# A change to a kernel

A Trainium2 kernel in Tile. Each change is traced through the code before it is run; then its result is given, and at the end why.

## The inputs

From the reference program:

~~~python
D_MODEL = 1024
BATCH = 1
SEQ = 1024
DEPTH = 1
MEM_LEN = 256
M_HEADS = 4
M_DQK = 128
M_DV = 256
CHUNK = 128
CONV_K = 4
D_HEADS = 8
D_HD = 64
D_DV = 2 * D_HD
Q_BLOCK = 128
C_HEADS = 4
C_DQK = 128
C_DV = 256
D_FF = 4 * D_MODEL
N_BRANCH = 3
EPS = 1e-6
M_QK_W = M_HEADS * M_DQK
M_V_W = M_HEADS * M_DV
D_Q_W = D_HEADS * 2 * D_HD
D_V_W = D_HEADS * D_DV
C_Q_W = C_HEADS * C_DQK
C_V_W = C_HEADS * C_DV
IN_SPLIT_SIZES = (M_QK_W, M_QK_W, M_V_W, M_HEADS, M_HEADS, M_V_W, D_Q_W, D_Q_W, D_V_W, C_Q_W)
IN_COLS = sum(IN_SPLIT_SIZES)
kernel_name = 'hybrid_mlstm_diffattn_memxattn_block'
_drawn_inputs = setup_inputs
def setup_inputs(seed: int = 0) -> dict:
    key = jax.random.key(seed)
    ks = iter(jax.random.split(key, 40))
    def nrm(shape, scale):
        return scale * jax.random.normal(next(ks), shape, jnp.float32)
    def gain(shape):
        return 1.0 + nrm(shape, 0.02)
    L = DEPTH
    return {
        'x': nrm((BATCH, SEQ, D_MODEL), 1.0),
        'mem': nrm((BATCH, MEM_LEN, D_MODEL), 1.0),
        'norm_mix_g': gain((L, D_MODEL)),
        'w_in': nrm((L, D_MODEL, IN_COLS), D_MODEL ** -0.5),
        'b_igate': nrm((L, M_HEADS), 0.1),
        'b_fgate': jnp.linspace(3.0, 6.0, M_HEADS, dtype=jnp.float32)[None, :] + nrm((L, M_HEADS), 0.1),
        'conv_w': nrm((L, CONV_K, 2 * M_QK_W), CONV_K ** -0.5),
        'conv_b': nrm((L, 2 * M_QK_W), 0.02),
        'm_norm_g': gain((L, M_V_W)),
        'dq_norm_g': gain((L, D_HD)),
        'dk_norm_g': gain((L, D_HD)),
        'lam_q1': nrm((L, D_HD), 0.1),
        'lam_k1': nrm((L, D_HD), 0.1),
        'lam_q2': nrm((L, D_HD), 0.1),
        'lam_k2': nrm((L, D_HD), 0.1),
        'subln_g': gain((L, D_DV)),
        'cq_norm_g': gain((L, C_DQK)),
        'ck_norm_g': gain((L, C_DQK)),
        'mem_norm_g': gain((L, D_MODEL)),
        'w_mem_kv': nrm((L, D_MODEL, C_Q_W + C_V_W), D_MODEL ** -0.5),
        'w_gate': nrm((L, D_MODEL, N_BRANCH * D_MODEL), D_MODEL ** -0.5),
        'b_gate': nrm((L, N_BRANCH * D_MODEL), 0.02),
        'w_proj_m': nrm((L, M_V_W, D_MODEL), M_V_W ** -0.5),
        'w_proj_d': nrm((L, D_V_W, D_MODEL), D_V_W ** -0.5),
        'w_proj_c': nrm((L, C_V_W, D_MODEL), C_V_W ** -0.5),
        'w_out': nrm((L, D_MODEL, D_MODEL), D_MODEL ** -0.5),
        'norm_mlp_g': gain((L, D_MODEL)),
        'w_up': nrm((L, D_MODEL, D_FF), D_MODEL ** -0.5),
        'w_down': nrm((L, D_FF, D_MODEL), D_FF ** -0.5),
    }
def setup_inputs(seed=0):
    import zlib
    import numpy as np
    out = dict(_drawn_inputs(seed))
    spreads = {}
    factors = {'norm_mix_g': 2.979,
     'b_igate': 64.0,
     'conv_b': 61.391,
     'm_norm_g': 46.861,
     'dq_norm_g': 6.212,
     'dk_norm_g': 6.11,
     'lam_k2': 3.673,
     'subln_g': 34.201,
     'cq_norm_g': 8.0,
     'ck_norm_g': 8.0,
     'mem_norm_g': 8.0,
     'b_gate': 8.0,
     'norm_mlp_g': 8.98}
    for name, (base, spread) in spreads.items():
        noise = np.random.default_rng([zlib.crc32(name.encode()), seed]).standard_normal(out[name].shape)
        drawn = base * np.exp(spread * noise) if base else spread * noise
        out[name] = __import__('jax').numpy.asarray(drawn.astype(out[name].dtype))
    for name, factor in factors.items():
        out[name] = (out[name] * factor).astype(out[name].dtype)
    return out
~~~

## The kernel

This version passes the check below. Parts that the changes do not touch are left out, as marked.

~~~python
import math
from contextlib import ExitStack
import numpy as np
import concourse.bass as bass
import concourse.tile as tile
from concourse import mybir
from concourse.masks import make_identity
F32 = mybir.dt.float32
F32R = mybir.dt.float32r
AF = mybir.ActivationFunctionType
ALU = mybir.AluOpType
AX = mybir.AxisListType
PSUM = bass.MemoryType.PSUM
P = 128
# ... lines 15 to 25 left out
class Banks:
    def __init__(self, enter, name):
        self.pools = [enter(name=f"{name}{i}", bufs=1, space=PSUM) for i in range(8)]
    def tile(self, shape, dt, tag, name):
        return self.pools[int(tag[-1])].tile(shape, dt, tag=tag, name=name)
class Ring:
    def __init__(self, pools, again=0):
        self.pools, self.i, self.again = pools, -1, again
    def tile(self, *a, **k):
        if self.i == self.again - 1:
            self.i, self.again = -1, 0
        self.i += 1
        return self.pools[self.i % len(self.pools)].tile(*a, **k)
# ... lines 39 to 46 left out
class Layer:
    def __init__(self, tc, a, out):
        self.tc, self.nc, self.a, self.out = tc, tc.nc, a, out
        self.V, self.A = InOrder(tc, tc.nc.vector), tc.nc.scalar
        self.n = 0
    def name(self, s):
        self.n += 1
        return f"{s}_{self.n}"
# ... lines 55 to 87 left out
    def load_w(self, src, n, kper):
# ... lines 89 to 91 left out
        for k0 in range(0, nk, kper):
# ... lines 93 to 96 left out
            for i in range(kper):
                out.append((t[:, 0, i * n : (i + 1) * n], t[:, 1, i * n : (i + 1) * n]))
# ... lines 99 to 177 left out
    def mem_kv(self, pool, tmp, xs):
# ... lines 179 to 218 left out
        for g in range(2):
            w = self.load_w(a["wkv"][1 + g], 512, 2)
            yield
# ... lines 222 to 259 left out
    def branch_c(self, pool):
        nc, a = self.nc, self.a
        V = nc.vector
# ... lines 263 to 265 left out
        def stream():
            for t in range(NT):
                ps = self.mm_tile()
                for k in range(NK):
                    s = slice(t * P, (t + 1) * P)
                    self.mm3(ps, (self.hT[:, k, 0, s], self.hT[:, k, 1, s]), w[k], k == 0, k == NK - 1)
                    if k < NK - 1:
                        yield
# ... lines 274 to 281 left out
                yield
            for _ in range(64):
                next(self.gates)
                yield
        def turn(t):
# ... lines 287 to 291 left out
            Q[t].append(qT)
# ... lines 293 to 338 left out
        add = lambda p, f, *x: items.append((p, lambda: f(*x)))
# ... lines 340 to 352 left out
    def gate_load(self, pool=None):
# ... lines 354 to 363 left out
        self.gw.append((t[:, 0], t[:, 1]))
        self.gate_n = n + 1
    def gate_steps(self, runs):
# ... lines 367 to 369 left out
        for run in runs:
            for r in range(run):
# ... lines 372 to 374 left out
                for q in range(4):
# ... lines 376 to 380 left out
                    for k in range(NK):
# ... lines 382 to 385 left out
                        if k < NK - 1:
                            yield
# ... lines 388 to 390 left out
                    yield
# ... lines 392 to 401 left out
    def m_gates(self, pool, gi, gf):
        nc = self.nc
        V = nc.vector
# ... lines 405 to 423 left out
        V.scalar_tensor_tensor(out=s, in0=s, scalar=2.0, in1=u, op0=ALU.mult, op1=ALU.mult)
        V.scalar_tensor_tensor(out=s, in0=f_, scalar=0.0, in1=s, op0=ALU.min, op1=ALU.subtract)
        V.memset(z, 0.0)
        V.tensor_tensor_scan(b, s, z, 0.0, op0=ALU.add, op1=ALU.add)
        V.tensor_sub(aa, i_, b)
        V.tensor_tensor_scan(ca, aa, aa, NEG, op0=ALU.max, op1=ALU.max)
# ... lines 430 to 432 left out
        yield
# ... lines 434 to 442 left out
        yield
# ... lines 444 to 466 left out
        yield
# ... lines 468 to 474 left out
    def branch_m(self, pool, gp, tail, gnext):
        nc, a = self.nc, self.a
        V, G = nc.vector, nc.gpsimd
# ... lines 478 to 490 left out
        def pieces():
            while src:
                d, hd, s, n = src.pop(0)
                d[hd] = []
                for k in range(0, NK, 2):
                    raw = self.rp.tile([P, 528], F32, tag="raw", name=self.name("raw"))
                    nc.sync.dma_start(raw[:, 0 : 2 * n].rearrange("p (k n) -> p k n", k=2), s[:, k : k + 2, :])
                    for i in range(2):
                        t = self.wp.tile([P, 2, 264], F32R, tag="w", name=self.name("w"))
                        self.split(t[:, 0, 0:n], t[:, 1, 0:n], raw[:, i * n : (i + 1) * n])
                        d[hd].append((t[:, 0, 0:n], t[:, 1, 0:n]))
                        yield
# ... lines 503 to 506 left out
        def v_tile(hd, t):
            w, n = wv[hd], 264 if hd == 3 else 256
            ps = self.mm_tile(n)
            for k in range(NK):
                s = slice(t * P, (t + 1) * P)
                self.mm3(ps, (self.hT[:, k, 0, s], self.hT[:, k, 1, s]), w[k], k == 0, k == NK - 1)
                if k < NK - 1:
                    yield
# ... lines 515 to 519 left out
            yield
        def f_tile(w, m, hf, use):
            ps = self.mm_tile()
            s, c = slice(hf * 512, (hf + 1) * 512), slice(m * P, (m + 1) * P)
            for k in range(NK):
                self.mm3(ps, (w[k][0][:, c], w[k][1][:, c]), (self.hT[:, k, 0, s], self.hT[:, k, 1, s]), k == 0, k == NK - 1)
                if k < NK - 1:
                    yield
            use(ps)
            yield
        def conv(hd, hf, j, ps):
# ... lines 531 to 537 left out
            h["pre"].append(x)
# ... lines 539 to 549 left out
            h["cv"].append(c)
# ... lines 551 to 662 left out
        def ogate(hd, hf, ps):
            t_ = pool.tile([P, 512], F32, tag="tho", name=self.name("tho"))
            nc.scalar.activation(t_, ps, AF.Tanh, scale=0.5)
            H[hd, hf]["tho"].append(t_)
        filler = self.gates
        def stream():
            for t in range(NT):
                yield from v_tile(3, t)
            for n in range(8):
                hd, hf = heads[n // 2], n % 2
                H[hd, hf] = {"pre": [], "cv": [], "tho": []}
                for j in range(2):
                    yield from f_tile(wqk[hd], j, hf, lambda ps: conv(hd, hf, j, ps))
                if hd != 3:
                    for i in range(4):
                        yield from v_tile(hd, hf * 4 + i)
                for m in range(2):
                    yield from f_tile(wo[hd], m, hf, lambda ps: ogate(hd, hf, ps))
                if n == 0:
                    for _ in range(32):
                        next(filler)
                        yield
            for i in range(tail * 32):
# ... lines 686 to 688 left out
                yield
# ... lines 690 to 694 left out
        add = lambda p, f, *x: items.append((p, lambda: f(*x)))
# ... lines 696 to 705 left out
        add(96, src.append, (wqk, -1, None, 0)) if False else None
# ... lines 707 to 718 left out
        for n in range(8):
            hd, hf = heads[n // 2], n % 2
            e = Epos[n]
            late = n == 0
# ... lines 723 to 739 left out
    def d_gemm(self, pool, kv, done):
        nc = self.nc
        V = nc.vector
        late = []
        def prep(raws, rr, vh):
# ... lines 745 to 762 left out
            def k_():
# ... lines 764 to 768 left out
                kv.append((qT, kk[:, 0], kk[:, 1], vh, rr))
# ... lines 770 to 788 left out
        yield
        for j in range(16):
# ... lines 791 to 795 left out
            for i in range(4):
                t = hf * 4 + i
                ps = self.mm_tile(384)
                for k in range(NK):
# ... lines 800 to 810 left out
                    while late and late[0][0] <= i * NK + k:
                        late.pop(0)[1]()
                    if k < NK - 1:
                        yield True
# ... lines 815 to 820 left out
                vh.append(v)
                V.tensor_reduce(rr[:, i], scr.rearrange("p (a d) -> p a d", a=4), axis=AX.X, op=ALU.add)
                raws.append(rw)
                yield True
            rl = rr.rearrange("p a b -> p (a b)")
            self.rsqrt_mean(rl, rl, 64, 16)
            late = prep(raws, rr, vh)
            assert j < 4 or done[0] >= (j // 2 - 1) * 8
        for n in range(NK * 4):
            next(self.gates)
            while late and late[0][0] <= n:
                late.pop(0)[1]()
            yield True
    def branch_d(self, pool, sums, gemm, kv, done):
        nc = self.nc
        V = nc.vector
# ... lines 837 to 875 left out
        def combine(s):
            n = (s % 8 + 1) * P
            pe, t8 = info[s]
            V.reciprocal(t8[:, 6:8], t8[:, 4:6])
            V.scalar_tensor_tensor(
                out=t8[:, 7:8], in0=t8[:, 7:8], scalar=t8[:, 4:5], in1=self.nlam, op0=ALU.mult, op1=ALU.mult
            )
            V.scalar_tensor_tensor(
                out=pe[0][:, 0:n], in0=pe[1][:, 0:n], scalar=t8[:, 7:8], in1=pe[0][:, 0:n], op0=ALU.mult, op1=ALU.add
            )
        def turn(s, h2):
# ... lines 887 to 896 left out
            info[s].append(aT)
# ... lines 898 to 921 left out
        def norm(hh, part):
            o = oS[hh]
            if part == 0:
# ... lines 925 to 930 left out
            if part == 1:
                V.tensor_mul(o, o, info["so"].unsqueeze(2).broadcast_to([P, 4, P]))
            if part == 2:
# ... lines 934 to 939 left out
        for n in range(60):
            fill(1)
            if n % 4 == 3:
                next(sums, None)
        for s in range(NS + 4):
# ... lines 945 to 967 left out
            if s < NS:
                fill(1)
                combine(s)
# ... lines 971 to 976 left out
    def h_sums(self, pool):
        nc, V, G = self.nc, self.nc.vector, self.nc.gpsimd
        for kp in range(4):
            b, ts = [], []
            for k in range(2):
                t = pool.tile([P, D], F32, tag=("dpe0", "daT")[kp % 2], name=self.name("hb"))
                V.tensor_add(t, f32(self.hT[:, 2 * kp + k, 0]), f32(self.hT[:, 2 * kp + k, 1]))
                b += [t[:, 0:512], t[:, 512:]]
                ts.append(t)
                yield
            V.tensor_sub(b[1], b[0], b[1])
            G.tensor_sub(b[0], b[2], b[0])
            yield
            V.tensor_sub(b[2], b[2], b[1])
            V.tensor_sub(b[3], b[3], b[2])
            for k in range(2):
                nc.sync.dma_start(self.hcd[kp, k], ts[k])
            yield
    def wino_gates(self, base):
        nc, V, A, G = self.nc, self.nc.vector, self.nc.scalar, self.nc.gpsimd
        one = lambda name, bufs=1: base.enter_context(tc.tile_pool(name=name, bufs=bufs, reuse_waits="tile"))
        tc = self.tc
        gtp, ev, x3, x6 = one("fgt", 2), one("fev", 2), one("fx3"), one("fx6")
        x5, x4, r0, r1, r2 = one("fx5"), one("fx4"), one("fr0"), one("fr1"), one("fr2")
        rr = Ring([r2, r1, r0])
# ... lines 1002 to 1016 left out
        def wsp():
            n = len(W)
            if n < 56:
# ... lines 1020 to 1023 left out
                W.append(t)
                if j == 6:
                    load(2 * u + 3 + kk)
        def x_(q, kp, i):
            if q >= 3:
                return X[q][:, kp, i]
            k, hf = divmod(q + 1, 2)
            return self.hT[:, 2 * kp + k, i, hf * 512 : hf * 512 + 512]
# ... lines 1032 to 1043 left out
        for u in range(4):
# ... lines 1045 to 1049 left out
            for j, (l, q) in enumerate(self.PROD):
                ps = self.mm_tile()
                for kp in range(4):
                    w = W[u * 14 + 2 * j + kp // 2]
                    c = slice(kp % 2 * P, kp % 2 * P + P)
                    self.mm3(ps, (w[:, 0, c], w[:, 1, c]), (x_(q, kp, 0), x_(q, kp, 1)), kp == 0, kp == 3)
                    if kp % 2:
# ... lines 1057 to 1076 left out
                    out(0, u2)
        self.pinned = False
    PROD = ((0, 0), (1, 2), (4, 4), (5, 5), (2, 6), (3, 3), (6, 1))
    def wino_t(self, b, V):
        G = self.nc.gpsimd
        t = self.xtp.tile([P, 4, 512], F32, tag="xt", name=self.name("xts"))
        V.tensor_sub(t[:, 0], b[:, 0], b[:, 1])
        G.tensor_sub(t[:, 2], b[:, 2], b[:, 0])
        V.tensor_sub(t[:, 1], b[:, 2], t[:, 0])
        V.tensor_sub(t[:, 3], b[:, 3], t[:, 1])
        return t
    def wino_x(self, kp, load):
        b = load(kp)
        t = self.wino_t(b, self.nc.vector)
        xo = self.xop[kp].tile([P, 7, 2, 512], F32R, tag="xo", name=self.name("xo"))
        self.split(xo[:, 0:3, 0], xo[:, 0:3, 1], b[:, 1:4])
        self.split(xo[:, 3:7, 0], xo[:, 3:7, 1], t)
        return xo
    def wino_s(self, r):
        G = self.nc.gpsimd
        G.tensor_add(r[:, 4], r[:, 0], r[:, 3])
        G.tensor_sub(r[:, 5], r[:, 4], r[:, 1])
        G.tensor_sub(r[:, 6], r[:, 1], r[:, 0])
        G.tensor_sub(r[:, 7], r[:, 2], r[:, 5])
    def wino_steps(self, srcs, wrp, wop, lead):
        raws, W = [], []
        def raw():
            n = len(raws)
            if n < len(srcs):
                r = wrp.tile([P, 8, P], F32, tag="wraw", name=self.name("wraw"))
                self.nc.sync.dma_start(r[:, 0:4], srcs[n])
                self.wino_s(r)
                raws.append(r)
        def wsp(n, split=self.split2, more=True):
            m = len(W)
            if m < len(srcs) and m <= n + lead:
                wo = wop.tile([P, 7, 2, P], F32R, tag="wo", name=self.name("wo"))
                split(wo[:, :, 0], wo[:, :, 1], raws[m][:, 1:8])
                W.append(wo)
            if more:
                raw()
        return raw, wsp, W
    def wino(self, ws, load, use, first, parts):
        V, A = self.V, self.A
        self.pinned = True
        runs = [(0, (0, 1)), (1, (0, 1, 2, 3)), (0, (2, 3))] + [(u, (0, 1, 2, 3)) for u in range(2, len(ws))]
        raw, wsp, W = self.wino_steps([ws[u][:, kp] for u, kps in runs for kp in kps], self.wrp, self.wop, 3)
        X = {}
        raw()
        wsp(0, self.split)
        X[0] = self.wino_x(0, load)
        wsp(0, self.split)
        X[1] = self.wino_x(1, load)
        X[2] = self.wino_x(2, load)
        raw()
        wsp(0, self.split)
        tl = lambda n: self.ev.tile([P, 512], F32, tag=n, name=self.name(n))
        def combine(ms, psum):
            m1, m2, m6, m7, m4, m5, m3 = ms
            u2, c11, u3, c21 = m1, m2, m7, m4
            if psum:
                u2, c11, u3, c21 = (tl(n) for n in ("u2", "c11", "u3", "c21"))
                A.copy(u2, m1)
            V.tensor_add(c11, u2, m2)
            V.tensor_add(u2, u2, m6)
            V.tensor_add(u3, u2, m7)
            V.tensor_add(c21, u3, m4)
            V.tensor_add(u3, u3, m5)
            V.tensor_add(u2, u2, m5)
            V.tensor_add(u2, u2, m3)
            return u2, c11, u3, c21
        todo = {}
        n = -1
        for r, (u, kps) in enumerate(runs):
            bank = lambda j: f"p{(7 * r + j + 4) % 8}"
            ps = [self.pw.tile([P, 512], F32, tag=bank(j), name=self.name(f"p{j}")) for j in range(7)]
            for kp in kps:
                n += 1
                if n == 2:
                    X[3] = self.wino_x(3, load)
# ... lines 1157 to 1163 stand in the diff
                    for f in todo.pop(n, []):
                        next(f)
            if r == 0:
                part = parts()
                for t, m in zip(part, ps):
                    A.copy(t, m)
                wsp(n)
            elif r == 2:
                for t, m in zip(part, ps):
# ... lines 1173 to 1184 stand in the diff
                g = use(u, cs)
                if r == 1:
                    late = g
                else:
                    for f in todo.pop(n, []):
                        next(f)
                    next(g)
                    todo.setdefault(n + 1, []).append(g)
        for g in sum(todo.values(), []):
            next(g)
        self.nwino = len(runs)
        self.pinned = False
    def k_tiles(self, pool, rawp, src):
        out = []
        for k in range(NK):
            raw = rawp.tile([P, D], F32, tag="kraw", name=self.name("kraw"))
            self.nc.sync.dma_start(raw, src[k])
            t = pool.tile([P, 2, D], F32R, tag="kt", name=self.name("kt"))
            self.split(t[:, 0], t[:, 1], raw)
            out.append(t)
        return out
    def group(self, w, x, use, outer):
        q4 = [(m, hf) for m in range(2) for hf in range(2)]
        def step(ps, m, hf, k):
            c = slice(m * P, (m + 1) * P)
            self.mm3(ps, (w[k][0][:, c], w[k][1][:, c]), (x(k, 0, hf), x(k, 1, hf)), k == 0, k == NK - 1)
        if outer:
            ps = [self.mm_tile() for _ in q4]
            for k in range(NK):
                for p, (m, hf) in zip(ps, q4):
                    step(p, m, hf, k)
            for p, (m, hf) in zip(ps, q4):
                use(m, hf, p)
        else:
            for m, hf in q4:
                p = self.mm_tile()
                for k in range(NK):
                    step(p, m, hf, k)
                use(m, hf, p)
    def tail(self):
        tc, nc, a = self.tc, self.nc, self.a
        V, G = nc.vector, nc.gpsimd
# ... lines 1227 to 1233 stand in the diff
        with ExitStack() as c0:
            E = lambda *x, **k: c0.enter_context(tc.tile_pool(*x, **k))
            one = E(name="tone", bufs=1)
            ones = one.tile([P, P], F32, name="ones")
            G.memset(ones, 1.0)
            rb = one.tile([P, D], F32, name="rb2")
            sp = E(name="ssq", bufs=1)
            ssq = sp.tile([P, D], F32, tag="ssq", name="ssq")
            self.gl = E(name="gl", bufs=2)
            with ExitStack() as c1:
                E = lambda *x, **k: c1.enter_context(tc.tile_pool(*x, **k))
                self.pmm, self.kmm, self.nmm = Banks(E, "pmm2"), 8, 3
                if True:
                    mtp = E(name="mtp", bufs=1)
                    mlp = E(name="mlp", bufs=16)
                    op = E(name="op", bufs=2)
                    hole = E(name="hole", bufs=1).tile([P, 7 * 256], F32, name="hole")
                    V.memset(hole[:, 0:1], 0.0)
                    ysp = Ring([E(name=f"ys{i}", bufs=1) for i in range(9)][::-1])
# ... lines 1253 to 1258 stand in the diff
                        ys = self.k_tiles(ysp, rawp, self.yd[b])
                        for g in range(4):
                            def merge(m, hf, ps):
                                ft = g * 2 + m
                                t = fetch(self.gdr, b * 8 + ft, hf)
                                if bi == 0:
                                    mg[ft, hf] = mlp.tile([P, 512], F32, tag="ml", name=self.name("mg"))
                                o = mg[ft, hf] if bi == 0 else t
                                V.scalar_tensor_tensor(out=o, in0=t, scalar=1.0, in1=ps, op0=ALU.add, op1=ALU.mult)
                                if bi == 1:
                                    G.tensor_add(mg[ft, hf], mg[ft, hf], t)
                                if bi == 2:
                                    V.tensor_add(t, mg[ft, hf], t)
                                    lo[ft, hf] = mlp.tile([P, 512], F32R, tag="ml", name=self.name("ml"))
                                    self.split(hi[ft][hf], lo[ft, hf], t)
                            w = self.load_w(a[("wpm", "wpd", "wpc")[b]][g], 256, 4)
                            self.group(w, lambda k, i, hf: cut(ys[k], i, hf), merge, g == 0)
                    for g in range(4):
                        def res(m, hf, ps):
                            f = g * 2 + m
                            s = slice(hf * 512, (hf + 1) * 512)
                            x = fetch(a["xT"], f, hf)
                            V.scalar_tensor_tensor(out=x, in0=ps, scalar=0.5, in1=x, op0=ALU.mult, op1=ALU.add)
                            nc.sync.dma_start(half(self.x1d, f, hf), x)
                            if f == 0:
                                nc.scalar.activation(ssq[:, s], x, AF.Square)
                            else:
                                q = op.tile([P, 512], F32, tag="sq", name=self.name("sq"))
                                nc.scalar.activation(q, x, AF.Square)
                                G.tensor_add(ssq[:, s], ssq[:, s], q)
                            h = op.tile([P, 512], F32, tag="h2", name=self.name("h2"))
                            nc.scalar.activation(h, x, AF.Copy, scale=self.vec[:, R_MLP + f : R_MLP + f + 1])
                            nc.sync.dma_start(half(self.h2d, f, hf), h)
                        w = self.load_w(a["wout"][g], 256, 4)
                        self.group(w, lambda k, i, hf: lo[k, hf] if i else hi[k][hf], res, g == 0)
            self.pw = Banks(lambda *x, **k: c9.enter_context(tc.tile_pool(*x, **k)), "pw")
            with ExitStack() as c1:
                E = lambda *x, **k: c1.enter_context(tc.tile_pool(*x, **k))
                one_ = lambda n: E(name=n, bufs=1)
                xo2, xo3, wr2, wr3, self.ev, wop1, self.xtp, self.xrp, xo0, xo1, wr0, wr1 = (
                    one_(n)
                    for n in ("xo2", "xo3", "wr2", "wr3", "ev", "wop1", "xtp", "xrp", "xo0", "xo1", "wr0", "wr1")
                )
                wop2 = [one_(f"wop2{i}") for i in range(3)]
                self.xop = (xo0, xo1, xo2, xo3)
                self.wrp, self.wop = Ring([wr0, wr1, wr2, wr3], 2), Ring([wop1, *wop2])
                dp, ap = one_("dgp"), one_("prt")
                def load(kp):
                    b = self.xrp.tile([P, 4, 512], F32, tag="xr", name=self.name("xr"))
                    nc.sync.dma_start(
                        b.rearrange("p (k h) n -> p k (h n)", k=2),
                        self.h2d[2 * kp : 2 * kp + 2].rearrange("k p n -> p k n"),
                    )
                    return b
                def use_up(u, cs):
                    b = self.xrp.tile([P, 4, 512], F32, tag="xr", name=self.name("rq"))
                    for i in (1, 3, 2, 0):
                        hf = i % 2
                        self.V.tensor_mul(cs[i], cs[i], rb[:, hf * 512 : (hf + 1) * 512])
                        self.A.activation(cs[i], cs[i], AF.Relu)
                        self.A.activation(b[:, i], cs[i], AF.Square)
                    self.A.dma_start(self.rd[u, :, 0:3], b[:, 1:4])
                    yield
                    t = self.wino_t(b, self.V)
                    nc.sync.dma_start(self.rd[u, :, 3:7], t)
                    yield
                def rstd():
                    bank = yield
                    ps = self.pw.tile([P, 512], F32, tag=bank, name=self.name("px"))
                    for t in range(NT):
                        self.mm(ps[:, t : t + 1], ssq[:, t * P : (t + 1) * P], ones[:, 0:1], start=True, stop=True)
                    st = dp.tile([P, NT], F32, tag="st", name="st2")
                    V.tensor_copy(st, ps[:, 0:NT])
                    self.rsqrt_mean(st, st, D, NT)
                    bank = yield
                    dg = dp.tile([P, NT, P], F32, tag="dg", name="dg")
                    for t in range(NT):
                        V.tensor_scalar_mul(dg[:, t], self.ident, st[:, t : t + 1])
                    for hf in range(2):
                        bank = yield
                        ps = self.pw.tile([P, 512], F32, tag=bank, name=self.name("px"))
                        for i in range(4):
                            self.mm(ps[:, i * P : (i + 1) * P], ones, dg[:, hf * 4 + i], start=True, stop=True)
                        nc.scalar.copy(rb[:, hf * 512 : (hf + 1) * 512], ps)
                    yield
                rs = rstd()
                next(rs)
                def parts():
                    t = [ap.tile([P, 512], F32, name=f"pt{i}") for i in range(3)]
                    t += [self.gl.tile([P, 512], F32, tag="gl", name=f"pt{i}") for i in (3, 4)]
                    q = sp.tile([P, D], F32, tag="ssq", name="pt5")
                    return t + [q[:, 0:512], q[:, 512:]]
                self.wino([a["wup"][u] for u in range(16)], load, use_up, rs.send, parts)
        self.down()
        c9.close()
    def down(self):
        tc, nc, a = self.tc, self.nc, self.a
        V = nc.vector
        half = lambda d, f, hf: d[f, :, hf * 512 : (hf + 1) * 512]
        with ExitStack() as c1:
            one_ = lambda n: c1.enter_context(tc.tile_pool(name=n, bufs=1))
            def accum(pool, n, pad):
                accs.extend(pool.tile([P, 512], F32, name=f"acc{len(accs) + i}") for i in range(n))
                if pad:
                    pool.tile([P, pad], F32, name=self.name("pad"))
            accs = []
            a0 = one_("acc0")
            accum(a0, 2, 128)
            x01 = one_("dx01")
# ... lines 1368 to 1381 stand in the diff
            xp = (((x00, 0, 3), (x01, 3, 2), (x02, 5, 2)), *(((x, 0, 3), (x, 3, 4)) for x in (x1, x2, x3)))
            acc = [accs[7 * g : 7 * g + 7] for g in range(4)]
            kp = lambda q: q if q < 16 else q - 16
            self.pinned = True
            V, A_ = self.V, self.A
            passes = [(p % 4, tuple(range(p, 4 + p))) for p in range(16)]
            last = len(passes) - 1
            steps = [(g, q) for g, qs in passes for q in qs]
            raw, wsp, W = self.wino_steps([a["wdown"][g][:, kp(q)] for g, q in steps], wr, wo, 2)
            X, use1, use9 = {}, {}, {}
            for n, (g, q) in enumerate(steps):
                use1.setdefault(q, n)
                use9[q] = n
            def xdma(q):
                X[q] = []
                for pool, i, n in xp[q % 4]:
                    t = pool.tile([P, n, 2, 512], F32R, tag=f"x{i}", name=self.name("xd"))
                    nc.sync.dma_start(f32(t[:, :, 1]), self.rd[kp(q), :, i : i + n])
                    X[q].append(t)
            def xsplit(q, parts=(0, 1, 2), split=self.split2):
                for i, t in enumerate(X[q]):
                    if i in parts:
                        split(t[:, :, 0], t[:, :, 1], f32(t[:, :, 1]))
            def operand(q, j):
                for t in X[q]:
                    if j < t.shape[1]:
                        return t[:, j, 0], t[:, j, 1]
                    j -= t.shape[1]
            def side(n):
                wsp(n)
                for q in use1:
                    if q >= 4 and use9[q - 4] == n:
                        xdma(q)
                for q in use1:
                    if q >= 3 and n == use1[q] - 3:
                        xsplit(q, (0,))
                    if q >= 3 and n == use1[q] - 2:
                        xsplit(q, (1, 2))
            xdma(0)
            raw()
            raw()
            xsplit(0, split=self.split)
            wsp(0, self.split, False)
            xdma(1)
            wsp(0, self.split)
            xsplit(1, split=self.split)
            xdma(2)
            wsp(0, self.split)
            xsplit(2, split=self.split)
            xdma(3)
            n = -1
            seen = set()
            for p, (g, qs) in enumerate(passes):
                A = acc[g]
                new = g not in seen
                seen.add(g)
                ps = [
                    self.pw.tile([P, 512], F32, tag=f"p{(7 * (self.nwino + p) + j + 4) % 8}", name=self.name(f"p{j}"))
                    for j in range(7)
                ]
                for run in (qs[0:1], qs[1:2], qs[2:4]) if p == last else [(q,) for q in qs]:
                    for j, (l, x) in enumerate(self.PROD):
                        for i, q in enumerate(run):
                            w = W[n + 1 + i]
                            self.mm3(ps[j], (w[:, l, 0], w[:, l, 1]), operand(q, x), q == qs[0], q == qs[-1])
                    n += len(run)
                    if q != qs[-1]:
                        side(n)
                if new:
                    for j, f, hf in ((1, 0, 1), (6, 0, 0), (4, 1, 1), (5, 1, 0)):
                        nc.sync.dma_start(A[j], half(self.x1d, 2 * g + f, hf))
                    V.tensor_sub(A[6], A[6], A[5])
                if p <= last - 4:
                    for j in range(7):
                        if new and j in (0, 2, 3):
                            A_.copy(A[j], ps[j])
                        else:
                            V.tensor_add(A[j], A[j], ps[j])
                    side(n)
                    if p == last - 4:
# ... lines 1462 to 1489 left out
                else:
                    m1, m2, m6, m7, m4, m5, m3 = ps
                    A_.copy(a1, m1)
                    add(a2, a2, m2)
                    add(a2, a2, a1)
                    o(0, 1, a2)
                    add(a1, a1, m6)
                    add(a6, a6, a1)
                    add(a1, a1, m7)
                    add(a4, a4, a1)
                    add(a4, a4, m4)
                    o(1, 1, a4)
                    add(a7, a7, a1)
                    add(a7, a7, m5)
                    o(1, 0, a7)
                    add(a6, a6, m5)
                    add(a6, a6, m3)
                    o(0, 0, a6)
            self.pinned = False
    def run(self):
        tc, nc = self.tc, self.nc
        with ExitStack() as ctx:
            E = lambda *x, **k: ctx.enter_context(tc.tile_pool(*x, **k))
            self.cp = E(name="consts", bufs=1)
            with tc.tile_pool(name="ctmp", bufs=1) as ctmp, tc.tile_pool(name="ptc", bufs=1, space=PSUM) as self.ptp:
# ... lines 1515 to 1534 left out
            with ExitStack() as c1:
                E1 = lambda *x, **k: c1.enter_context(tc.tile_pool(*x, **k))
                self.pmm = E1(name="pmm", bufs=1, space=PSUM)
                self.ptp = E1(name="ptp", bufs=2, space=PSUM)
                self.psc = E1(name="psc", bufs=2, space=PSUM)
                hp = E1(name="hp", bufs=1)
                self.hT = hp.tile([P, NK, 2, S], F32R, name="hT")
                with ExitStack() as c2:
                    E2 = lambda *x, **k: c2.enter_context(tc.tile_pool(*x, **k))
                    kv = E2(name="kv", bufs=1)
                    self.wp = E2(name="wp", bufs=4)
                    self.rp = E2(name="rp", bufs=3)
                    with tc.tile_pool(name="ptmp", bufs=1) as tmp0, tc.tile_pool(name="ptmp2", bufs=2) as tmp, tc.tile_pool(name="ptmp8", bufs=8) as tmp8:
                        class T:
                            def tile(_, shape, dt, tag, name):
                                p = tmp8 if tag == "xk" else tmp if tag in ("mx", "sq", "r1", "r4") else tmp0
                                return p.tile(shape, dt, tag=tag, name=name)
                        self.phase_x(kv, T())
                    self.gates = self.gate_steps((2, 1, 1, 1, 3))
                    with tc.tile_pool(name="pc", bufs=2) as pc, tc.tile_pool(name="pc1", bufs=1) as pc1, tc.tile_pool(name="pc3", bufs=5) as pc3, tc.tile_pool(name="pc4", bufs=6) as pc4, tc.tile_pool(name="wpc", bufs=8) as self.gwp, tc.tile_pool(name="rpc", bufs=2) as self.grp:
                        class T2:
                            def tile(_, shape, dt, tag, name):
                                p = {"cpe": pc4, "cpT": pc3, "cscr": pc1, "gt": pc1, "cqT": pc1}.get(tag, pc)
                                return p.tile(shape, dt, tag=tag, name=name)
# ... lines 1559 to 1561 left out
                gnext = cg.enter_context(tc.tile_pool(name="wgn", bufs=8, side="right"))
                with ExitStack() as c2:
                    E2 = lambda name, bufs: c2.enter_context(tc.tile_pool(name=name, bufs=bufs, reuse_waits="tile"))
# ... lines 1565 to 1567 left out
                        def tile(_, shape, dt, tag, name):
                            p = pm3 if tag == "pre" else pm if tag in ("tho", "cv", "Ch", "C", "hss", "den") else pm1
                            return p.tile(shape, dt, tag=tag, name=name)
                    self.gpool, self.gwp, self.grp = T3(), self.wp, self.rp
                    self.branch_m(T3(), gm, 1, gnext)
                with tc.tile_pool(name="wpg", bufs=13, reuse_waits="tile") as self.wp, tc.tile_pool(name="rpg", bufs=3, reuse_waits="tile") as self.rp:
                    self.gwp, self.grp = self.wp, self.rp
                    with ExitStack() as c3:
                        E3 = lambda name, bufs: c3.enter_context(tc.tile_pool(name=name, bufs=bufs, reuse_waits="tile"))
# ... lines 1577 to 1586 left out
                            def tile(_, shape, dt, tag, name):
                                tag = "dscr2" if tag == "gt" else tag
                                p = {
                                    "draw": pd5, "drr": pdv, "dv": pdv2, "dk": self.pd4, "dpe1": pdm, "daT": pd3, "dst": pd3,
                                    "dscr": pds, "dsg": pds, "dscr2": pdy, "y": pdy, "doS": pdo, "dso": pdo,
                                }.get(tag, pd)
                                return p.tile(shape, dt, tag=tag, name=name)
# ... lines 1594 to 1597 left out
                        sums = self.h_sums(self.gpool)
                        for n in range(32):
                            next(self.gates)
                            if n % 2 == 0:
                                next(sums)
                        cg.close()
                        self.pd4 = E3("pd4", 4)
                        self.branch_d(T4(), sums, gemm, kv, done)
# ... lines 1606 to 1649 left out
def kernel(**inputs):
    import concourse.bacc as bacc
    from concourse.bass_utils import run_bass_kernel_spmd
# ... lines 1653 to 1664 left out
~~~

## The check

Each version is built for the chip and then run in the instruction-level simulator with its race detector on. The run must end, and the outputs must be finite and agree with the reference within bounds. A version can fail by a data race, a semaphore race, a deadlock, NaN or inf, wrong values, a read of memory that it has not written, or a refusal by the build. The simulator fills memory that was never written with NaN and refuses most reads of bytes that still belong to an earlier tile. Tile gives a tile its slot at its first write; tiles of one tag take their slots in the order in which the code first writes them, while other ready work may be reordered; a deadlock over slots is found when the kernel is built.

## Change 1, to the kernel above

~~~diff
--- before.py
+++ after.py
@@ -1157,7 +1157,7 @@
                 w, x = W[n], X[kp]
                 for j, (l, q) in enumerate(self.PROD):
                     self.mm3(ps[j], (w[:, l, 0], w[:, l, 1]), (x[:, q, 0], x[:, q, 1]), kp == kps[0], kp == kps[-1])
-                    if (r, kp, j) in ((0, 1, 1), (1, 1, 6), (1, 2, 6), (1, 3, 3)):
+                    if (r, kp, j) in ((0, 1, 2), (1, 1, 3), (1, 2, 3), (1, 3, 3)):
                         first(bank(7))
                 if kp != kps[-1]:
                     wsp(n)
@@ -1173,12 +1173,15 @@
                     V.tensor_add(t, t, m)
                 wsp(n)
                 def whole():
-                    c = combine(part, False)
-                    yield
-                    yield from use(0, c)
+                    m1, m2, m6, m7, m4, m5, m3 = part
+                    for sums in (((m2, m1), (m1, m6), (m7, m1)), ((m4, m7), (m7, m5)), ((m1, m5), (m1, m3))):
+                        for o, i in sums:
+                            V.tensor_add(o, o, i)
+                        yield
+                    yield from use(0, (m1, m2, m7, m4))
                 next(late)
                 g = whole()
-                todo.update({n + 1: [late], n + 3: [g], n + 5: [g], n + 8: [g]})
+                todo.update({n + 1: [late], **{n + i: [g] for i in (6, 10, 14, 18, 19)}})
             else:
                 cs = combine(ps, True)
                 wsp(n)
@@ -1227,7 +1230,7 @@
         half = lambda d, f, hf: d[f, :, hf * 512 : (hf + 1) * 512]
         cut = lambda t, i, hf: t[:, i, hf * 512 : (hf + 1) * 512]
         def fetch(d, f, hf):
-            t = self.gl.tile([P, 512], F32, tag="gl", name=self.name("gl"))
+            t = gls.tile([P, 512], F32, tag="gl", name=self.name("gl"))
             nc.sync.dma_start(t, half(d, f, hf))
             return t
         c9 = ExitStack()
@@ -1253,6 +1256,7 @@
                     rawp = E(name="yrp", bufs=2)
                     self.rp = E(name="rp2", bufs=2)
                     self.wp = E(name="wp2", bufs=4)
+                    gls = Ring([self.gl, E(name="gl2", bufs=2)])
                     hi = [[mtp.tile([P, 512], F32R, name=f"mh{k}_{hf}") for hf in range(2)] for k in range(NK)]
                     mg, lo = {}, {}
                     for bi, b in enumerate((2, 0, 1)):
@@ -1368,14 +1372,14 @@
             x3 = one_("dx3")
             a1 = one_("acc1")
             accum(a1, 14, 0)
-            x02 = one_("dx02")
+            wr = [one_("dwr0"), one_("dwr1")]
             a2 = one_("acc2")
             accum(a2, 4, 0)
-            wr = [one_("dwr2")]
+            wr.append(one_("dwr2"))
             a3 = one_("acc3")
             accum(a3, 8, 768)
             x1, x2 = one_("dx1"), one_("dx2")
-            wr = Ring([one_("dwr0"), one_("dwr1")] + wr)
+            x02, wr = one_("dx02"), Ring(wr)
             wo = Ring([one_(f"dwo{i}") for i in range(3)])
             x00 = one_("dx00")
             accs = accs[2:] + accs[:2]
~~~

### Trace

1. The diff in order.
   - `wino`, `first(bank(7))`: the four trigger points move from j = 1, 6, 6, 3 to j = 2, 3, 3, 3. This touches tile `px` in PSUM tags `p3` and `p2`.
   - `whole()`: `combine(part, False)` becomes seven in-place adds in three groups with a yield after each. The schedule becomes n+6, 10, 14, 18, 19.
   - `fetch`: allocates from `gls` instead of `self.gl`.
   - New pool `gl2`, two slots of 2048 bytes per partition, placed last in its stack; `gls` is a Ring over `gl` and `gl2`.
   - `down`: `dx02` swaps place with `dwr0` and `dwr1`; the Ring is built later.

2. Does the `rstd` generator still get the right number of sends? `next(rs)` stops it at the first `bank = yield`. Send 1 (r=0, kp=1, j=2) writes `px` and computes `st`. Send 2 (1,1,3) builds `dg`. Sends 3 and 4 (1,2,3 and 1,3,3) fill the halves of `rb`, and the last `yield` absorbs the end. That is four points for four sends. r=0 has kps (0, 1) and r=1 has (0, 1, 2, 3), so every triple occurs once.

3. Which banks do they hit? `bank(j)` is (7r+j+4)%8. r=0 uses p4, p5, p6, p7, p0, p1, p2, with bank(7)=p3. r=1 uses p3, p4, p5, p6, p7, p0, p1, with bank(7)=p2. So `px` never shares a bank with an open group of its own run, and its `start=True` clears no other group's bits; the Trainium skill's PSUM page limits that clearing to the one bank written. p2 was r=0's seventh product, copied out by `A.copy(t, m)` before its slot is given again. Send 4 waits for the `nc.scalar.copy` of send 3's `px`, and r=2 takes p2 for j=0 after both. r=1's j=0 needs p3, freed by `V.tensor_copy(st, ps[:, 0:NT])`, which waits only on send 1.

4. Could the earlier points form a cycle? Between the old and new places in a j loop stand only `self.mm3` calls, so the emission order on the other engines does not change. The PE merely meets the `px` matmuls of sends 1 and 3 at another product. Send 3 reads `dg` from send 2, one kp earlier on the PE. There is no cycle, and `rb` is written in r=1 before `next(late)` in r=2 reads it.

5. Are the seven adds the old sums? The old aliases were u2=m1, c11=m2, u3=m7, c21=m4. Old: m2=m1+m2, m1+=m6, m7=m1+m7, m4=m7+m4, m7+=m5, m1+=m5, m1+=m3. New, as (o, i): m2+=m1, m1+=m6, m7+=m1, m4+=m7, m7+=m5, m1+=m5, m1+=m3. They are identical in order and operands. The tuple `(m1, m2, m7, m4)` equals the old return. `use_up` only indexes `cs[i]`, so a tuple serves. All operands are SBUF tiles, legal for the Vector engine.

6. Is `whole` resumed the right number of times? Yields: three in the loop, then two from `use_up`, so five resumptions do all its work. The new list has five entries. Run by hand: r=0 is n=0..1, r=1 n=2..5, r=2 n=6..7. At the end of r=2, n=7, so `todo` gets 8:[late] and 13, 17, 21, 25, 26:[g]. `late` is started by `next(late)` and finished at 8.

7. Are those keys ever popped? The inner pop stands under `if kp != kps[-1]`; run-end values are popped in the else branch. r=4 is n=12..15, so 13 is kp 1. 17 and 21 are kp 1 of r=5 and r=6. r=7 is n=24..27, so 25 is kp 1 and 26 is kp 2. All are inner pops. The later `setdefault(n + 1, [])` keys are 12, 16, 20, 24, 28, without collision. The last run leaves 64 to the closing loop, as its one remaining half.

8. Does the longer life of `part` meet another claimant? pt0 to pt2 lie in `prt`; pt3 and pt4 in both slots of `self.gl`; pt5 in the `ssq` slot. After `parts()` no printed line allocates tag `gl` or `ssq`, since `fetch` runs only in `merge` and `res`. `c0` closes after `c1`. Nobody waits for these slots until `down`, by which time n=26 is long past.

9. What about `xr`, with one slot? r=6 ends at n=23: its `next(g)` allocates `b`, and n=24 reads it in `wino_t`. At n=25 `whole` allocates `b`, at 26 it reads it, and at 27 r=7 allocates the next. Each tile's last read is emitted before the next first write, so the slot order has no inversion. `self.rd[0]` is complete after 26, well before `xdma(0)` in program order.

10. Is `gls` bound when `fetch` uses it? It is a local of `tail`, assigned before the `bi` loop; `fetch` reads it through the closure, and its calls are all inside that stack. The Ring alternates `gl`, `gl2`, each with two slots, so four rotate. Each fetched tile is written by its DMA before `scalar_tensor_tensor` reads it. pt3 and pt4 later wait for the last `gl` tiles to be released by the residual DMAs and the square and copy reads, which depend on nothing later.

11. Does `gl2` fit? It is 4096 bytes. Printed tiles beside it: c0 12800, mtp 32768, mlp 32768, op 8192, hole 7168, ys 73728, yrp 8192; assuming `load_w` stages 1024 columns, rp2 8192 and wp2 32768. That makes 216576 before and 220672 after, plus `consts`. The SBUF page gives about 208 KiB usable after scratch and 229376 bytes active. The old sum already exceeds 208 KiB and the old kernel builds, so either the reservation or the assumed `load_w` shape differs. The shape, the reservation and `consts` are left out; the total cannot be formed. This is a residual risk for H.

12. Do the moved `down` pools change addresses? dwr0+dwr1 is 2×4096 and dx02 is 2·2·512·4 = 8192, so the swap is byte-neutral. Offsets from the common base: dwr0/dwr1 at 70144, over wr2/wr3; dwr2 at 86528, over wop1; dx02 at 167424, over wr0/wr1. The Ring is still dwr0, dwr1, dwr2, and `x02` is bound before `xp` uses it.

13. Can the new overlay deadlock? The `wrp` Ring with `again=2` goes wr0, wr1, wr0, wr1, wr2, wr3, and so on; raw 63 falls in wr1, raw 61 in wr3. `x02`'s first DMA must therefore wait for the split of raw 63, an earlier instruction needing nothing from `down`. dwr0 and dwr1 wait for the splits of raws 60 and 61. Every wait points backward.

14. Weighing. Counts, banks, sums and slot order close from printed lines. The riskiest new access is `whole`'s late `xr` tile at n=25, closed by the reads of r=6's `wino_t` at n=24. The remaining doubt is the 4 KiB of `gl2`. The forecast is a pass.

Verdict before the run: it passes the check (chance of passing: 87 in 100).

### Result

The version passed the check.

## Why change 1 passed

A near version deadlocked:

~~~text
DeadlockException: Deadlock detected!
Tile wraw_2683_16893 (needed by I-16894, InstDMACopy from kernel.py::1107) is waiting for a slot of tag 'wraw' of pool 'wr2' (bufs=1); all of that tag's slots are held by wraw_2661_16728.
Tile wraw_2693_16944 (needed by I-16945, InstDMACopy from kernel.py::1107) is waiting for a slot of tag 'wraw' of pool 'wr3' (bufs=1); all of that tag's slots are held by wraw_2671_16779.
Tile xd_2872_18349 (needed by I-18350, InstDMACopy from kernel.py::1403) is waiting for a slot of tag 'x0' of pool 'dx00' (bufs=1); all of that tag's slots are held by xd_2848_18250.
[cut]
~~~

From that version to this one:

~~~diff
--- before.py
+++ after.py
@@ -1182,5 +1182,5 @@
                 next(late)
                 g = whole()
-                todo.update({n + 1: [late], **{n + i: [g] for i in (6, 10, 14, 18, 22)}})
+                todo.update({n + 1: [late], **{n + i: [g] for i in (6, 10, 14, 18, 19)}})
             else:
                 cs = combine(ps, True)
~~~

The riskiest place is `whole()`'s use of pool `xrp`, which has one slot for tag `xr`. With n=7 at the end of r=2, keys 13, 17 and 21 do the three add groups. Key 25 enters `use_up`, which writes `b`, and key 26 runs `wino_t`, the last read of `b`. Run r=7 covers n=24 to 27, and its own `next(g)` takes `xr` at n=27, after that read. The final 19 in `(6, 10, 14, 18, 19)` keeps this order.

With 22, the last resumption falls at n=29. At n=27, r=7's `b` needs the slot that `whole`'s `b` holds until n=29. At n=28, r=7's `wino_t` comes first in code for the single `xt` slot, yet it reads r=7's `b`; `whole`'s `wino_t` comes after it. Each waits for the other. One rule that closes the cycle is the check's text: tiles of one tag are first written in code order.

The printed message names `wraw` in `wr2` and `wr3`, and `x0` in `dx00`. These are likely work stuck behind the cycle; the text is cut and no `xr` line is shown. The differing line is the only change, so the cause lies in that resumption.

On a chip. No chip run of this version is shown, and a pass in the simulator leaves that open.

The trace in hindsight. The forecast was right. Step 9 decided it: `xr` is taken at n=25, read at 26 and taken again at 27, after r=6's read at 24. Steps 6 and 7 supply the keys it needs. Recounted: 17 runs and 64 products, so n ends at 63 and key 64 is left to the closing loop; 216576 and 220672 bytes; offsets 70144, 86528 and 167424. Step 11 rested on an assumed `load_w` shape and left-out `consts`; the result settles that `gl2` fits. The pass also settles that steps 4 and 13 found no slot cycle. Step 9 did not mention the one-slot `xt`, which closes the near version's cycle.

To carry over. When the steps of a generator are rescheduled among others that share one-slot tags, list by index each tile's first write and last read. Check that, where another user takes the slot between them, the last read does not wait for work on that user's tile.
